# Earlier cache loads for the second attention layer, plus reordering around the layer boundary and in the attention loop

A Trainium2 kernel in raw Bass, reviewed for correctness before it was run.

## The reference

~~~python
import math
import jax, jax.numpy as jnp
from jax import lax
import numpy as np
D_MODEL = 1024
BATCH = 1
SEQ = 128
DEPTH = 2
DEC_BATCH = 1
DEC_SEQ = 512
PAST_LEN = 128
GRID_W = 64
Q_BLOCK = 128
EPS = 1e-6
ROPE_THETA = 10000.0
N_MLA = (DEPTH + 1) // 2
N_GQA = DEPTH // 2
MLA_HEADS = 16
MLA_NOPE = 64
MLA_ROPE = 32
MLA_V = 64
Q_LORA = 384
KV_LORA = 256
KV_DIM = KV_LORA + MLA_ROPE
MLA_SCALE = 1.0 / math.sqrt(MLA_NOPE + MLA_ROPE)
GQA_HEADS = 16
GQA_KV_HEADS = 4
GQA_GROUP = GQA_HEADS // GQA_KV_HEADS
GQA_HEAD_DIM = 64
GQA_SCALE = 1.0 / math.sqrt(GQA_HEAD_DIM)
N_GROUPS = 4
EXPERTS_PER_GROUP = 4
N_EXPERTS = N_GROUPS * EXPERTS_PER_GROUP
TOP_K = 2
EXPERT_FF = 256
kernel_name = "hybrid_mla_gqa_hmoe_diffusion_step"
def rms_norm(x, g):
    xf = x.astype(jnp.float32)
    y = xf * lax.rsqrt(jnp.mean(xf * xf, axis=-1, keepdims=True) + EPS)
    return (y * g.astype(jnp.float32)).astype(x.dtype)
def modulate(h, shift, scale):
    return h * (1 + scale[:, None, :]) + shift[:, None, :]
def axial_rope_tables(n_tokens, rot_dim, dtype):
    rows = n_tokens // GRID_W
    t = jnp.arange(rows * GRID_W)
    row = (t // GRID_W).astype(jnp.float32)
    col = (t % GRID_W).astype(jnp.float32)
    axis_dim = rot_dim // 2
    inv = jnp.power(ROPE_THETA, -jnp.arange(0, axis_dim, 2, dtype=jnp.float32) / axis_dim)
    ang = jnp.concatenate([row[:, None] * inv, col[:, None] * inv], axis=-1)
    return jnp.cos(ang).astype(dtype), jnp.sin(ang).astype(dtype)
def apply_rope(x, cos, sin):
    xp = x.reshape(x.shape[:-1] + (x.shape[-1] // 2, 2))
    x0, x1 = xp[..., 0], xp[..., 1]
    c = cos[None, :, None, :]
    s = sin[None, :, None, :]
    return jnp.stack([x0 * c - x1 * s, x0 * s + x1 * c], axis=-1).reshape(x.shape)
def block_attention(q, k, v, scale):
    B, Tq = q.shape[:2]
    nb = Tq // Q_BLOCK
    qb = q.reshape((B, nb, Q_BLOCK) + q.shape[2:]).swapaxes(0, 1)
    def one_block(qblk):
        s = jnp.einsum('bqhgd,bkhd->bhgqk', qblk, k).astype(jnp.float32) * scale
        p = jax.nn.softmax(s, axis=-1).astype(v.dtype)
        return jnp.einsum('bhgqk,bkhe->bqhge', p, v)
    out = lax.map(one_block, qb)
    return out.swapaxes(0, 1).reshape((B, Tq) + out.shape[3:])
def mla_project(h, w_dq, g_q, w_uq, w_dkv, g_kv):
    B, T, _ = h.shape
    q = (rms_norm(h @ w_dq, g_q) @ w_uq).reshape(B, T, MLA_HEADS, MLA_NOPE + MLA_ROPE)
    kv = h @ w_dkv
    c_kv = rms_norm(kv[..., :KV_LORA], g_kv)
    return q[..., :MLA_NOPE], q[..., MLA_NOPE:], c_kv, kv[..., KV_LORA:]
def mla_attend(q_nope, q_pe, keys, w_uk, w_uv, w_o):
    B, T = q_nope.shape[:2]
    q_lat = jnp.einsum('bthn,chn->bthc', q_nope, w_uk)
    q = jnp.concatenate([q_lat, q_pe], axis=-1)[:, :, None]
    k = keys[:, :, None, :]
    v = keys[:, :, None, :KV_LORA]
    o = block_attention(q, k, v, MLA_SCALE)[:, :, 0]
    o = jnp.einsum('bthc,chv->bthv', o, w_uv).reshape(B, T, MLA_HEADS * MLA_V)
    return o @ w_o
def gqa_project(h, w_qkv, g_q, g_k):
    B, T, _ = h.shape
    qkv = h @ w_qkv
    nq = GQA_HEADS * GQA_HEAD_DIM
    nk = GQA_KV_HEADS * GQA_HEAD_DIM
    q = rms_norm(qkv[..., :nq].reshape(B, T, GQA_HEADS, GQA_HEAD_DIM), g_q)
    k = rms_norm(qkv[..., nq:nq + nk].reshape(B, T, GQA_KV_HEADS, GQA_HEAD_DIM), g_k)
    v = qkv[..., nq + nk:].reshape(B, T, GQA_KV_HEADS, GQA_HEAD_DIM)
    return q, k, v
def gqa_attend(q, k, v, w_o):
    B, T = q.shape[:2]
    qg = q.reshape(B, T, GQA_KV_HEADS, GQA_GROUP, GQA_HEAD_DIM)
    o = block_attention(qg, k, v, GQA_SCALE).reshape(B, T, GQA_HEADS * GQA_HEAD_DIM)
    return o @ w_o
def hier_moe(h, w_group, b_group, w_exp, b_exp, w_gate, w_up, w_down):
    B, T, D = h.shape
    xt = h.reshape(B * T, D)
    N = xt.shape[0]
    g_prob = jax.nn.softmax((xt @ w_group).astype(jnp.float32) + b_group.astype(jnp.float32), axis=-1)
    g_w, g_idx = lax.top_k(g_prob, 1)
    e_logits = ((xt @ w_exp).astype(jnp.float32) + b_exp.astype(jnp.float32)).reshape(N, N_GROUPS, EXPERTS_PER_GROUP)
    idx = jnp.broadcast_to(g_idx[:, :, None], (N, 1, EXPERTS_PER_GROUP))
    e_in = jnp.take_along_axis(e_logits, idx, axis=1)[:, 0]
    e_val, e_idx = lax.top_k(e_in, TOP_K)
    e_w = jax.nn.softmax(e_val, axis=-1) * g_w
    expert_id = g_idx * EXPERTS_PER_GROUP + e_idx
    combine = jnp.sum(jax.nn.one_hot(expert_id, N_EXPERTS, dtype=jnp.float32) * e_w[..., None], axis=1)
    hid = jax.nn.silu(jnp.einsum('nd,edf->nef', xt, w_gate)) * jnp.einsum('nd,edf->nef', xt, w_up)
    hid = hid * combine[:, :, None].astype(hid.dtype)
    out = jnp.einsum('nef,efd->nd', hid, w_down)
    return out.reshape(B, T, D)
def setup_inputs(seed: int = 0) -> dict:
    key = jax.random.key(seed)
    ks = iter(jax.random.split(key, 40))
    f32 = jnp.float32
    D = D_MODEL
    def nrm(shape, scale):
        return scale * jax.random.normal(next(ks), shape, f32)
    def gain(shape):
        return 1.0 + 0.05 * jax.random.normal(next(ks), shape, f32)
    return {
        "x_prompt": nrm((BATCH, SEQ, D), 1.0),
        "x_sample": nrm((DEC_BATCH, DEC_SEQ, D), 1.0),
        "cache_mla": nrm((DEC_BATCH, N_MLA, PAST_LEN, KV_DIM), 1.0),
        "cache_gqa": nrm((DEC_BATCH, N_GQA, PAST_LEN, 2, GQA_KV_HEADS, GQA_HEAD_DIM), 1.0),
        "c": nrm((DEC_BATCH, D), 1.0),
        "c_ctx": nrm((D,), 1.0),
        "ada_w": nrm((DEPTH, D, 6 * D), 0.5 * D ** -0.5),
        "ada_b": nrm((DEPTH, 6 * D), 0.01),
        "norm_mix": gain((DEPTH, D)),
        "norm_ffn": gain((DEPTH, D)),
        "mla_w_dq": nrm((N_MLA, D, Q_LORA), D ** -0.5),
        "mla_q_norm": gain((N_MLA, Q_LORA)),
        "mla_w_uq": nrm((N_MLA, Q_LORA, MLA_HEADS * (MLA_NOPE + MLA_ROPE)), Q_LORA ** -0.5),
        "mla_w_dkv": nrm((N_MLA, D, KV_DIM), D ** -0.5),
        "mla_kv_norm": gain((N_MLA, KV_LORA)),
        "mla_w_uk": nrm((N_MLA, KV_LORA, MLA_HEADS, MLA_NOPE), KV_LORA ** -0.5),
        "mla_w_uv": nrm((N_MLA, KV_LORA, MLA_HEADS, MLA_V), KV_LORA ** -0.5),
        "mla_w_o": nrm((N_MLA, MLA_HEADS * MLA_V, D), (MLA_HEADS * MLA_V) ** -0.5),
        "gqa_w_qkv": nrm((N_GQA, D, (GQA_HEADS + 2 * GQA_KV_HEADS) * GQA_HEAD_DIM), D ** -0.5),
        "gqa_q_norm": gain((N_GQA, GQA_HEAD_DIM)),
        "gqa_k_norm": gain((N_GQA, GQA_HEAD_DIM)),
        "gqa_w_o": nrm((N_GQA, GQA_HEADS * GQA_HEAD_DIM, D), (GQA_HEADS * GQA_HEAD_DIM) ** -0.5),
        "moe_w_group": nrm((DEPTH, D, N_GROUPS), D ** -0.5),
        "moe_b_group": nrm((DEPTH, N_GROUPS), 0.01),
        "moe_w_expert": nrm((DEPTH, D, N_EXPERTS), D ** -0.5),
        "moe_b_expert": nrm((DEPTH, N_EXPERTS), 0.01),
        "moe_w_gate": nrm((DEPTH, N_EXPERTS, D, EXPERT_FF), D ** -0.5),
        "moe_w_up": nrm((DEPTH, N_EXPERTS, D, EXPERT_FF), D ** -0.5),
        "moe_w_down": nrm((DEPTH, N_EXPERTS, EXPERT_FF, D), EXPERT_FF ** -0.5),
        "final_norm": gain((D,)),
    }
def reference(x_prompt, x_sample, cache_mla, cache_gqa, c, c_ctx,
              ada_w, ada_b, norm_mix, norm_ffn,
              mla_w_dq, mla_q_norm, mla_w_uq, mla_w_dkv, mla_kv_norm, mla_w_uk, mla_w_uv, mla_w_o,
              gqa_w_qkv, gqa_q_norm, gqa_k_norm, gqa_w_o,
              moe_w_group, moe_b_group, moe_w_expert, moe_b_expert, moe_w_gate, moe_w_up, moe_w_down,
              final_norm):
    n_lat = x_sample.shape[1]
    cos_mla, sin_mla = axial_rope_tables(n_lat, MLA_ROPE, x_sample.dtype)
    cos_gqa, sin_gqa = axial_rope_tables(n_lat, GQA_HEAD_DIM, x_sample.dtype)
    xp, xs = x_prompt, x_sample
    mla_states, gqa_states = [], []
    for l in range(DEPTH):
        j = l // 2
        mod_p = (jax.nn.silu(c_ctx) @ ada_w[l] + ada_b[l])[None]
        mod_s = jax.nn.silu(c) @ ada_w[l] + ada_b[l]
        sh_a_p, sc_a_p, gt_a_p, sh_m_p, sc_m_p, gt_m_p = jnp.split(mod_p, 6, axis=-1)
        sh_a_s, sc_a_s, gt_a_s, sh_m_s, sc_m_s, gt_m_s = jnp.split(mod_s, 6, axis=-1)
        hp = modulate(rms_norm(xp, norm_mix[l]), sh_a_p, sc_a_p)
        hs = modulate(rms_norm(xs, norm_mix[l]), sh_a_s, sc_a_s)
        if l % 2 == 0:
            prm = (mla_w_dq[j], mla_q_norm[j], mla_w_uq[j], mla_w_dkv[j], mla_kv_norm[j])
            qn_p, qpe_p, ckv_p, kpe_p = mla_project(hp, *prm)
            keys_p = jnp.concatenate([ckv_p, kpe_p], axis=-1)
            mix_p = mla_attend(qn_p, qpe_p, keys_p, mla_w_uk[j], mla_w_uv[j], mla_w_o[j])
            mla_states.append(keys_p)
            qn_s, qpe_s, ckv_s, kpe_s = mla_project(hs, *prm)
            qpe_s = apply_rope(qpe_s, cos_mla, sin_mla)
            kpe_s = apply_rope(kpe_s[:, :, None], cos_mla, sin_mla)[:, :, 0]
            keys_s = jnp.concatenate([cache_mla[:, j], jnp.concatenate([ckv_s, kpe_s], axis=-1)], axis=1)
            mix_s = mla_attend(qn_s, qpe_s, keys_s, mla_w_uk[j], mla_w_uv[j], mla_w_o[j])
        else:
            q_p, k_p, v_p = gqa_project(hp, gqa_w_qkv[j], gqa_q_norm[j], gqa_k_norm[j])
            mix_p = gqa_attend(q_p, k_p, v_p, gqa_w_o[j])
            gqa_states.append(jnp.stack([k_p, v_p], axis=2))
            q_s, k_s, v_s = gqa_project(hs, gqa_w_qkv[j], gqa_q_norm[j], gqa_k_norm[j])
            q_s = apply_rope(q_s, cos_gqa, sin_gqa)
            k_s = apply_rope(k_s, cos_gqa, sin_gqa)
            k_all = jnp.concatenate([cache_gqa[:, j, :, 0], k_s], axis=1)
            v_all = jnp.concatenate([cache_gqa[:, j, :, 1], v_s], axis=1)
            mix_s = gqa_attend(q_s, k_all, v_all, gqa_w_o[j])
        xp = xp + gt_a_p[:, None, :] * mix_p
        xs = xs + gt_a_s[:, None, :] * mix_s
        moe_prm = (moe_w_group[l], moe_b_group[l], moe_w_expert[l], moe_b_expert[l],
                   moe_w_gate[l], moe_w_up[l], moe_w_down[l])
        hp = modulate(rms_norm(xp, norm_ffn[l]), sh_m_p, sc_m_p)
        hs = modulate(rms_norm(xs, norm_ffn[l]), sh_m_s, sc_m_s)
        xp = xp + gt_m_p[:, None, :] * hier_moe(hp, *moe_prm)
        xs = xs + gt_m_s[:, None, :] * hier_moe(hs, *moe_prm)
    y_prompt = rms_norm(xp, final_norm)
    y_sample = rms_norm(xs, final_norm)
    new_mla = jnp.stack(mla_states, axis=1)
    new_gqa = jnp.stack(gqa_states, axis=1)
    return (y_prompt, y_sample, new_mla, new_gqa)
_drawn_inputs = setup_inputs
def setup_inputs(seed=0):
    import zlib
    import numpy as np
    out = dict(_drawn_inputs(seed))
    spreads = {}
    factors = {'cache_mla': 4.451,
     'cache_gqa': 5.08,
     'ada_b': 3.662,
     'mla_q_norm': 8.0,
     'gqa_q_norm': 8.0,
     'moe_b_group': 5.744,
     'moe_b_expert': 8.0}
    for name, (base, spread) in spreads.items():
        noise = np.random.default_rng([zlib.crc32(name.encode()), seed]).standard_normal(out[name].shape)
        drawn = base * np.exp(spread * noise) if base else spread * noise
        out[name] = __import__('jax').numpy.asarray(drawn.astype(out[name].dtype))
    for name, factor in factors.items():
        out[name] = (out[name] * factor).astype(out[name].dtype)
    return out
~~~

## The kernel before

This version passed the check below.

Parts that the change does not touch are left out, as marked.

~~~python
from contextlib import ExitStack
import numpy as np
import concourse.bass as bass
from concourse import mybir
F32 = mybir.dt.float32
I32 = mybir.dt.int32
ALU = mybir.AluOpType
ACT = mybir.ActivationFunctionType
AX = mybir.AxisListType
ds = bass.ds
P = 128
D = 1024
KD = D // P
NTILE = 5
LAT = NTILE - 1
NKEYT = 6
KEYS = NKEYT * P
LKEYS = 5 * P
EPS = 1e-6
HEADS = 16
PAIR = HEADS // 2
NOPE, ROPE, VD = 64, 32, 64
QD = NOPE + ROPE
QL, KVL = 384, 256
KV = KVL + ROPE
KVH, HD = 4, 64
NG, EPG = 4, 4
NE = NG * EPG
NR = NG + NE
FF = 256
TOK = NTILE * P
PAIRS = 2 * TOK
SLOT_TILES = (PAIRS - NE) // P + NE
GRID_W = 64
BANK = 512
SLOT = 4096
NSLOT = 4
PER_PAIR = 2 * NTILE
STEPS = PAIR * PER_PAIR
ADA_G = 4
ADA_Q = P // ADA_G
AW = 384
ADA_N = 6 * D // AW
ADA_START = 6
PART_ROWS = ((0, 2 * KD), (2 * KD, 6 * KD))
KCH, QCH = KEYS // 2, TOK // 2
MAKES = ("k", "k", "q", "q", "q", "q")
MAKE_AT = (0, 1, 3, 6, 7, 8)
ADA_AT = (2, 9)
PROMPT_AT = 4
NQ, NK = HEADS * HD, KVH * HD
SCALE = (QD ** -0.5, HD ** -0.5)
ROUNDS = (SLOT_TILES - 2) // 2
LOOPED = 2 * ROUNDS
MASKED = -3.0e38
C_ID, C_ONE, C_TRI, C_CM = 0, P, 2 * P, 3 * P
C_SM = C_CM + LAT * ROPE
C_CG = C_SM + LAT * ROPE
C_SG = C_CG + LAT * HD
C_CQ = C_SG + LAT * HD
C_R4 = C_CQ + TOK
C_TI = C_R4 + NG
C_RND = C_TI + SLOT_TILES
C_OV = C_RND + ROUNDS
C_END = C_OV + NTILE
MODC = 4 * KD
STATS = {"mix0": (0, 0), "ffn0": (1, 1), "mix1": (2, 6), "ffn1": (3, 9), "end": (4, 14)}
VB_COND, VB_QN, VB_END = 0, 16, 19
# ... lines 69 to 74 left out
RING = NSLOT * SLOT
ARENA = RING + 28032
G_KEYS = LKEYS // 2 + P
R_SH = 0
R_EX = R_SH + NTILE * (NG + 1)
R_W = R_EX + NTILE * (NG + 1)
R_FREE = R_W + 2 * NTILE
R_M = R_FREE + NTILE * (NG + NE + NG + NE + 2 * EPG + 4 + NG + 2 * EPG + 2 * NE)
def program(nc, ctx, A, O):
    def sb(name, cols, dt=F32):
        return ctx.enter_context(nc.sbuf_tensor(name, [P, cols], dt))
# ... lines 86 to 88 left out
    def S(name, layer=None):
        key = name if layer is None else f"{name}_{layer}"
        if key not in sems:
            sems[key] = ctx.enter_context(nc.semaphore(key))
        return sems[key]
    const = sb("const", C_END)
    X = sb("X", NTILE * D)
# ... lines 96 to 102 left out
    ssq, rstd, st = sb("ssq", NTILE), sb("rstd", NTILE), sb("st", 2 * NTILE)
    hst, hsum, hinv = sb("hst", HEADS), sb("hsum", HEADS), sb("hinv", HEADS)
    pst = sb("pst", 3 * (HEADS + KVH))
    arena = sb("arena", ARENA)
    expert, slot_i = sb("expert", SLOT_TILES, I32), sb("slot_i", 2 * NTILE, I32)
    rounds = sb("rounds", 2, I32)
    ps = ctx.enter_context(nc.psum_tensor("ps", [P, 8 * BANK], F32))
    slots = nc.dram_tensor("slot_rows", (SLOT_TILES * P, D), F32).ap()
    modraw = [nc.dram_tensor(f"mod_raw{l}", (ADA_G, 2, 6 * D), F32).ap() for l in range(2)]
    modrow = [nc.dram_tensor(f"mod_rows{l}", (2, 6, D), F32).ap() for l in range(2)]
    ident, ones, tri = const[:, C_ID:C_ID + P], const[:, C_ONE:C_ONE + P], const[:, C_TRI:C_TRI + P]
    def bank(b, n=BANK, at=0):
        return ps[:, b * BANK + at:b * BANK + at + n]
    def ring(at, n):
        return arena[:, at:at + n]
    def ar(at, n):
        return arena[:, RING + at:RING + at + n]
    def xt(t):
        return X[:, t * D:(t + 1) * D]
    w_wo0, w_wo1, w_uq = ring(0, SLOT), ring(SLOT, SLOT), ring(SLOT, 6144)
    ada_slot = (ring(10240, KD * AW), ring(13312, KD * AW), ring(0, KD * AW), ring(3072, KD * AW))
    gate_a = ring(10240, 2 * D)
    y_rows = ring(0, NTILE * D)
    w_dq, w_dkv, w_uk, w_uv = ar(0, KD * QL), ar(3072, KD * KV), ar(15232, 2 * D), ar(19008, 2 * D)
    m_key, m_ql, m_rope, kvn_row = ar(17280, NKEYT * KV), ar(25216, 2 * QL), ar(25984, 2 * ROPE), ar(9216, KVL)
    x_junk, m_junk = ar(13312, D), ar(5376, QL + KVL)
    m_V, m_kT, m_qT = ar(0, NKEYT * D), ar(6144, 4 * KEYS), ar(9216, 4 * TOK)
    m_ckvT, m_qlT = ar(11776, 2 * KEYS), ar(13312, 3 * TOK)
    g_qT, g_V, g_kT = ar(0, HEADS * TOK), ar(10240, NKEYT * NK), ar(15872, KVH * G_KEYS)
    g_qk, g_a, g_b, g_cache = ar(17664, 2 * (NQ + NK)), ar(20224, NQ + NK), ar(21504, NQ + NK), ar(22784, NK)
    xn = [lambda t, o=o: ar(o + (t % 2) * D, D) for o in (21120, 23040)]
    hT = [lambda t, o=o: ar(o + (2 + t % 2) * D, D) for o in (21120, 23040)]
    Pb = (ar(17280, 2 * LKEYS), ar(17664, 2 * LKEYS))
    PT = (ar(18560, 4 * LKEYS), ar(18944, 4 * LKEYS))
    oT = (ar(21120, PAIR * TOK), ar(21504, PAIR * TOK))
    mod_raw = (ar(26624, AW), ar(26624 + AW, AW))
    modg, zeros = ar(27392, ADA_G * P), ar(27904, P)
    vecb = modg[:, 0:P]
    e_h, e_hT, e_junk, e_r, e_row = ar(0, NTILE * D), ar(6144, 2 * D), ar(8192, D), ar(9216, 1600), ar(11776, 4 * D)
    gate_m, norm_row = ar(11776, 2 * D), ar(13824, D)
    e_xs, e_xsT = ar(17280, 2 * D), ar(19328, 2 * D)
    e_sil, e_hid, e_hidT, e_y = ar(21376, 2 * FF), ar(21888, 2 * FF), ar(22400, 2 * FF), ar(22912, 2 * D)
    e_g = [ar(2 * D * b, 2 * D) for b in range(4)]
    w_pair = e_r[:, R_W:R_W + 2 * NTILE]
    def step(s):
        m, r = divmod(s, PER_PAIR)
        it, odd = divmod(r, 2)
        return m, it, 2 * m + odd, P if it == 0 else LKEYS
    def pbuf(l, s, n):
        return Pb[l][:, (s % 2) * LKEYS:(s % 2) * LKEYS + n]
    def ptbuf(l, s, n):
        return PT[l][:, (s % 4) * LKEYS:(s % 4) * LKEYS + n]
    def scores(s, keys):
        at = (s % 2) * 2 * BANK
        return split(ps[:, at:at + 2 * BANK], 2)[:, :, 0:keys // 2] if keys > P else split(ps[:, at:at + keys], 1)
    def g_keys_of(j):
        if j == NKEYT - 1:
            return ((0, LKEYS // 2, P, 0),)
        half = LKEYS // 2
# ... lines 162 to 222 left out
    def _(sp):
        def load(sem, dst, src, cols, off=0):
# ... lines 225 to 227 left out
            ha = (kk + 1) // 2
            sp.dma_start(w[:, 0:ha], src[:, 0:ha, off:off + cols]).then_inc(sem, 16)
            sp.dma_start(w[:, ha:kk], src[:, ha:kk, off:off + cols]).then_inc(sem, 16)
        def load_ada(j):
            if j >= 4:
                sp.wait_ge(S("ada_made"), j - 3 if j < ADA_START else j - 1)
            load(ada_landed(j)[0], ada_at(j), A["ada_w"][j // ADA_N], AW, (j % ADA_N) * AW)
        def load_gu(l, t, e):
            s = place[("gu", l, t)][0]
            w = split(ring(s * SLOT, SLOT), KD)
            for m, name in enumerate(("moe_w_gate", "moe_w_up")):
                src = A[name][l][ds(e, 1)].rearrange("e (k p) n -> p (e k) n", p=P)
                sp.dma_start(w[:, :, m * FF:(m + 1) * FF], src).then_inc(S(f"ring_landed{s}"), 16)
        def load_dn(l, t, e):
            s = place[("dn", l, t)][0]
            w = split(ring(s * SLOT, 2 * D), 2)
            src = A["moe_w_down"][l][ds(e, 1)].rearrange("e (k p) n -> p (e k) n", p=P)
            for k in range(2):
                sp.dma_start(w[:, k:k + 1], src[:, k:k + 1]).then_inc(S(f"ring_landed{s}"), 16)
        def load_rows(l, t, u, used=None):
            if used is not None:
                sp.wait_ge(S("xs_used", l), used)
            sp.dma_start(e_xs[:, (u % 2) * D:(u % 2 + 1) * D], slots[ds(t * P, P), :]).then_inc(S(f"xs_landed{u % 2}", l), 16)
        def expert_of(t):
            return sp.value_load(expert[0:1, ds(t, 1)], min_val=0, max_val=NE - 1)
        def experts(l):
            R = rounds_needed(sp, l)
# ... lines 255 to 257 left out
            load_dn(l, 0, e)
            sp.wait_ge(S("rows_scattered", l), 16 * 2 * NTILE)
            load_rows(l, 0, 0)
            load_rows(l, 1, 1)
            load_rows(l, 2, 0, 1)
            def turn(t, u, before=None):
                e, e_next = expert_of(t), expert_of(t + 1)
                sp.wait_ge(S("gu_done", l), t)
                load_gu(l, u + 1, e_next)
                if u + 2 < SLOT_TILES:
                    load_rows(l, t + 2, u, t + 1)
                if u >= 2:
                    sp.wait_ge(S("y_done", l), t - 1 if before is None else before)
                load_dn(l, u, e)
            turn(1, 1)
            with sp.Fori(1, ROUNDS) as i:
                with sp.If(i < R):
                    for u in range(2):
                        turn(i * 2 + u, u + 2)
            before = sp.value_load(rounds[0:1, 1:2], min_val=1, max_val=LOOPED - 1)
            for t in range(LOOPED, SLOT_TILES - 1):
                turn(R * 2 + (t - LOOPED), t, before if t == LOOPED else R * 2 + (t - LOOPED - 1))
            e = expert_of(R * 2 + (SLOT_TILES - 1 - LOOPED))
            sp.wait_ge(S("y_done", l), R * 2 + (SLOT_TILES - 2 - LOOPED))
            load_dn(l, SLOT_TILES - 1, e)
            return R
        def after_experts(name, R):
            s, _, n = place[name]
            kind, l, t = order[n - NSLOT]
            sp.wait_ge(S("gu_done" if kind == "gu" else "y_done", l), R * 2 + (t - LOOPED + 1))
            sp.nop().then_inc(S("slots_used"), 1)
            with sp.Fori(0, ROUNDS) as i:
                with sp.If(i >= R):
                    sp.nop().then_inc(S(f"ring_landed{s}"), 32)
            return S(f"ring_landed{s}")
        for j in range(ADA_START):
            load_ada(j)
        load(S("dq_landed"), w_dq, A["mla_w_dq"][0], QL)
        load(S("dkv_landed"), w_dkv, A["mla_w_dkv"][0], KV)
        load(S("uk_landed"), w_uk, A["mla_w_uk"], D)
        load(S("uv_landed"), w_uv, A["mla_w_uv"], D)
        sp.wait_ge(S("ada_made"), 4)
        load(S("uq_landed"), w_uq, A["mla_w_uq"], HEADS * P)
        load(S("wo_landed", 0), w_wo0, A["mla_w_o"][0], BANK, 0)
        for j in range(ADA_START, ADA_START + 2 * PAIR):
            load_ada(j)
        sp.wait_ge(S("made"), len(MAKES) * PAIR)
        load(S("wo_landed", 0), w_wo1, A["mla_w_o"][0], BANK, BANK)
        R = experts(0)
        for b in range(3):
            sem = after_experts((f"qkv{b}", 1, 0), R)
            load(sem, slot_of((f"qkv{b}", 1, 0), SLOT), A["gqa_w_qkv"][0], BANK, b * BANK)
        sem = after_experts(("gwo0", 1, 0), R)
        load(sem, slot_of(("gwo0", 1, 0), SLOT), A["gqa_w_o"][0], BANK, 0)
        sp.wait_ge(S("projected", 1), NTILE)
        load(S("wo_landed", 1), w_wo0, A["gqa_w_o"][0], BANK, BANK)
        for j in range(ADA_START + 2 * PAIR, 2 * ADA_N):
            load_ada(j)
        experts(1)
        for t in range(NTILE):
            sp.wait_ge(S("y_ready"), t + 1)
            dst = O[0][0] if t == 0 else O[1][0, (t - 1) * P:t * P, :]
            sp.dma_start(dst, y_rows[:, t * D:(t + 1) * D]).then_inc(S("results_stored"), 16)
        sp.wait_ge(S("results_stored"), 16 * NTILE)
    @block.gpsimd
    def _(pool):
        pool.memset(zeros, 0.0).then_inc(S("zero_made"), 1)
        pool.wait_ge(S("zero_made"), 1)
        pool.wait_ge(S("turned_out", 0), NKEYT)
        for t in range(SLOT_TILES):
            pool.dma_start(split_rows(slots[t * P:(t + 1) * P, :]), bmid(zeros, KD)).then_inc(S("table_zeroed"), 16)
        pool.wait_ge(S("table_zeroed"), 16 * SLOT_TILES)
        for l in range(2):
            pool.wait_ge(S("routed", l), 1)
            for t in range(NTILE):
                for c in range(2):
                    pool.indirect_dma_start(
                        slots, bass.IndirectOffsetOnAxis(ap=slot_i[:, 2 * t + c:2 * t + c + 1], axis=0),
                        e_h[:, t * D:(t + 1) * D], None).then_inc(S("rows_scattered", l), 16)
            pool.wait_ge(S("rows_scattered", l), 16 * 2 * NTILE)
            pool.wait_ge(S("last_stored"), 32 * (l + 1))
# ... lines 339 to 347 left out
    def _(act):
# ... lines 349 to 393 left out
        def scale(l, t):
            if t == 0:
                act.wait_ge(S("weighted"), l + 1)
            act.wait_ge(S(f"gathered{t % 4}"), 32 * (2 * l + t // 4 + 1 if t % 4 == 0 else l + 1))
            a = e_g[t % 4][:, 0:D]
            act.activation(a, a, ACT.Copy, scale=w_pair[:, t:t + 1]).then_inc(S("scaled"), 1)
        def heads(l, hook):
            g = l * STEPS
            for s in range(STEPS + 2):
                if s >= 2:
                    j = s - 2
# ... lines 405 to 408 left out
                    act.activation(ptbuf(l, j, keys), ps[:, 4 * BANK:4 * BANK + keys], ACT.Copy).then_inc(S("pt_ready"), 1)
                if s < STEPS:
                    keys = step(s)[3]
                    act.wait_ge(S("max_ready"), g + s + 1)
                    b = s % HEADS
                    act.activation(split(pbuf(l, s, keys), 2 if keys > P else 1), scores(s, keys), ACT.Exp, bias=hst[:, b:b + 1],
                                   accum_out=hsum[:, b:b + 1]).then_inc(S("exp_ready"), 1)
                    hook(l, *divmod(s, PER_PAIR))
        def key_out(m, c):
            act.wait_ge(S("made"), len(MAKES) * m + c + 1)
            at = (2 * m % 4) * KEYS + c * KCH
            act.activation(m_kT[0:NOPE, at:at + KCH], bank(7, KCH)[0:NOPE], ACT.Copy).then_inc(S("made_even"), 1)
        def hook(l, m, r):
            if l == 0 and m + 1 < PAIR and r < 2:
                key_out(m + 1, r)
# ... lines 424 to 433 left out
                for v in range(2):
                    rows_in(gate_a[:, v * D:(v + 1) * D], l, 2, v, S("gates_a", l))
                for v in range(2):
                    for n, c in ((0, 4), (1, 3)):
                        rows_in(e_row[:, (2 * v + n) * D:(2 * v + n + 1) * D], l, c, v, S("rows_e", l))
                act.dma_start(split(rw[:], KD)[:, :, 0:NG], A["moe_w_group"][l].rearrange("(k p) n -> p k n", p=P))\
                    .then_inc(S("router_landed", l), 16)
                act.dma_start(split(rw[:], KD)[:, :, NG:NR], A["moe_w_expert"][l].rearrange("(k p) n -> p k n", p=P))\
                    .then_inc(S("router_landed", l), 16)
        def experts(l):
            def hT_out(t):
                act.wait_ge(S("h_turned", l), t + 1)
                if t >= 2:
                    act.wait_ge(S("logits", l), t - 1)
                act.activation(e_hT[:, (t % 2) * D:(t % 2 + 1) * D], ps[:, 0:D], ACT.Copy).then_inc(S("hT_out", l), 1)
            for t in range(NTILE):
                if t >= 1:
                    hT_out(t - 1)
                act.wait_ge(S("mix_out"), NTILE * l + t + 1)
                square(t, e_junk)
                root(f"ffn{l}", t, t + 1, t)
            hT_out(NTILE - 1)
            act.wait_ge(S("shifted", l), 1)
            act.activation(r_ex, r_sh, ACT.Exp).then_inc(S("r_exp", l), 1)
            if l == 0:
                mod_fetch(1, 0)
            act.wait_ge(S("h_ready", l), NTILE)
            for v in range(2):
                rows_in(gate_m[:, v * D:(v + 1) * D], l, 5, v, S("gates_m", l))
            def sil(t, u):
                act.wait_ge(S("gu_done", l), t + 1)
                act.activation(e_sil[:, (u % 2) * FF:(u % 2 + 1) * FF], bank(2 + u % 2, FF), ACT.Silu).then_inc(S("sil_ready", l), 1)
            def y_out(t, u, r, last=False):
                act.wait_ge(S("y_done", l), t + 1)
                act.wait_ge(S(f"y_stored{u % 2}", l), r * 16 + 16)
                y = e_y[:, (u % 2) * D:(u % 2 + 1) * D]
                act.activation(y, ps[:, 6 * BANK:8 * BANK], ACT.Copy).then_inc(S("y_out", l), 1)
                act.wait_ge(S("y_out", l), t + 2)
                stored = S("last_stored") if last else S(f"y_stored{u % 2}", l)
                act.dma_start(slots[ds(t * P, P), :], y).then_inc(stored, 16)
            act.drain().then_inc(S("y_out", l), 1)
            for b in range(2):
                act.drain().then_inc(S(f"y_stored{b}", l), 16)
            R = rounds_needed(act, l)
            sil(0, 0)
            with act.Fori(0, ROUNDS) as i:
                with act.If(i < R):
                    for u in range(2):
                        sil(i * 2 + (u + 1), u + 1)
                        y_out(i * 2 + u, u, i)
            for k in range(SLOT_TILES - LOOPED):
                if k + 1 < SLOT_TILES - LOOPED:
                    sil(R * 2 + (k + 1), k + 1)
                y_out(R * 2 + k, k, R + k // 2, k >= SLOT_TILES - LOOPED - 2)
        r_sh, r_ex = e_r[:, R_SH:R_SH + NTILE * (NG + 1)], e_r[:, R_EX:R_EX + NTILE * (NG + 1)]
        mod_out(0)
        act.wait_ge(S("inputs"), 16 * len(inputs))
        for t in range(NTILE):
            square(t, x_junk)
# ... lines 493 to 519 left out
            else:
                turned_m(t - 1)
        turned_m(NTILE - 1)
        act.wait_ge(S("state_stored", 0), 16)
        def values_out(j):
            act.wait_ge(S("v_made"), j + 1)
            act.activation(m_V[:, j * D:(j + 1) * D], ps[:, 0:2 * BANK], ACT.Copy).then_inc(S("v_even"), 1)
        for c in range(2):
            key_out(0, c)
            values_out(2 * c)
        values_out(4)
        heads(0, hook)
        experts(0)
        def square_g(t):
            act.wait_ge(S("combined", 0), t + 1)
            square(t, e_junk)
        scale(0, 0)
        scale(0, 1)
        square_g(0)
        root("mix1", 0, 1)
        scale(0, 2)
        square_g(1)
        root("mix1", 1, 2, 1)
        scale(0, 3)
        square_g(2)
        scale(0, 4)
        square_g(3)
        square_g(4)
        root("mix1", 2, NTILE, 2)
        act.dma_start(g_V[:, 0:NK], A["cache_gqa"][0, 0, :, 1].rearrange("t h d -> t (h d)")).then_inc(S("cache_landed"), 16)
        act.dma_start(g_cache, A["cache_gqa"][0, 0, :, 0].rearrange("t h d -> t (h d)")).then_inc(S("cache_landed"), 16)
        def turned_g(t):
            j = t if t > 0 else 5 if t == 0 else 0
            act.wait_ge(S("turned", 1), t + 2)
            if t >= 0:
                for half in range(2):
                    for odd in range(2):
                        q_of = split(g_qT[half * HD:(half + 1) * HD], HEADS)[:, odd::2, t * P:(t + 1) * P]
                        act.activation(q_of, split(ps[odd * HD:(odd + 1) * HD, 5 * BANK:7 * BANK], 8), ACT.Copy, scale=SCALE[1])
            for half, at, n, start in g_keys_of(j):
                last = act.activation(split(g_kT[half * HD:(half + 1) * HD, :], KVH)[:, :, at:at + n],
                                      split(bank(7)[0:HD, :], KVH)[:, :, start:start + n], ACT.Copy)
            last.then_inc(S("turned_out", 1), 1)
        turned_g(-1)
        for t in range(NTILE):
            act.wait_ge(S("projected", 1), t + 1)
            if t >= 2:
                act.wait_ge(S("turned", 1), t)
            act.activation(g_qk[:, (t % 2) * (NQ + NK):(t % 2 + 1) * (NQ + NK)], ps[:, 2 * BANK:2 * BANK + NQ + NK], ACT.Copy)
            j = t if t > 0 else 5
            act.activation(g_V[:, j * NK:(j + 1) * NK], bank(4, NK, NK), ACT.Copy).then_inc(S("proj_out", 1), 1)
            act.wait_ge(S("proj_mean", 1), t + 1)
            act.activation(pst[:, 40:60], pst[:, 20:40], ACT.Sqrt).then_inc(S("proj_root", 1), 1)
            if t == 0:
                act.wait_ge(S("qk_ready"), 1)
                act.dma_start(O[3][0, 0, :, 0].rearrange("t h d -> t (h d)"), g_qk[:, NQ:NQ + NK]).then_inc(S("state_stored", 1), 16)
                act.wait_ge(S("proj_out", 1), 1)
                act.dma_start(O[3][0, 0, :, 1].rearrange("t h d -> t (h d)"), g_V[:, 5 * NK:6 * NK]).then_inc(S("state_stored", 1), 16)
            else:
                turned_g(t - 1)
# ... lines 580 to 582 left out
        act.wait_ge(S("turned_out", 1), NKEYT)
        heads(1, hook)
        experts(1)
        act.dma_start(norm_row, A["final_norm"].unsqueeze(0).broadcast_to([P, D])).then_inc(S("final_landed"), 16)
# ... lines 587 to 595 left out
    def _(dve):
# ... lines 597 to 601 left out
        def modulation(l, part):
# ... lines 603 to 614 left out
            if part == 0:
                dve.wait_ge(S("mod_turned"), l + 1)
                nc.vector.tensor_copy(modc[:, MODC * l:MODC * (l + 1)], bank(4, MODC)).then_inc(S("mod_cols"), 1)
                settle()
        def row_stats(name, a, b, batch=0):
# ... lines 620 to 625 left out
        def norm(l, t):
            if t >= 2:
                dve.wait_ge(S("n_turned", l), t - 1)
            nc.vector.tensor_scalar(xn[l](t), xt(t), rstd[:, t:t + 1], None, ALU.mult).then_inc(S("xn_ready", l), 1)
        def mod_cols(l, t):
            v = 0 if t == 0 else 1
            dve.wait_ge(S("n_turned", l), t + 1)
# ... lines 633 to 653 left out
        def latent_out(l, m):
            dve.wait_ge(S("pv_done"), (l * PAIR + m) * NTILE + NTILE)
            nc.vector.tensor_copy(oT_block(l, m, 1, LAT), bank(6)).then_inc(S("oT_latent"), 1)
        def heads(l, hook):
            g = l * STEPS
            for s in range(STEPS + 1):
                if s < STEPS:
                    b = s % HEADS
                    dve.wait_ge(S("scored"), g + s + 1)
                    nc.vector.tensor_reduce(hst[:, b:b + 1], scores(s, step(s)[3]), AX.XY, ALU.max, negate=True)\
                        .then_inc(S("max_ready"), 1)
                if s >= 1:
# ... lines 666 to 670 left out
                    nc.vector.tensor_scalar(pbuf(l, j, keys), pbuf(l, j, keys), hinv[:, b:b + 1], None, ALU.mult)\
                        .then_inc(S("p_ready"), 1)
                if s < STEPS:
                    hook(l, *divmod(s, PER_PAIR))
            latent_out(l, PAIR - 1)
        def key_out(m, c):
# ... lines 677 to 679 left out
        def query_out(m, i):
# ... lines 681 to 683 left out
            nc.vector.tensor_tensor(m_qT[:, at:at + QCH], bank(7, QCH), const[:, C_CQ + c * QCH:C_CQ + (c + 1) * QCH], ALU.mult)\
                .then_inc(S("made_out"), 1)
        def hook(l, m, r):
            if l == 0 and m + 1 < PAIR and r in MAKE_AT:
                i = MAKE_AT.index(r)
# ... lines 689 to 725 left out
        def post_g(t):
            W = NQ + NK
            qk = g_qk[:, (t % 2) * W:(t % 2 + 1) * W]
            heads_ = HEADS + KVH
            dve.wait_ge(S("proj_out", 1), t + 1)
            nc.vector.tensor_tensor(g_a, qk, qk, ALU.mult)
            settle()
            nc.vector.tensor_reduce(pst[:, 0:20], split(g_a, heads_), AX.X, ALU.add)
            settle()
            nc.vector.tensor_scalar(pst[:, 20:40], pst[:, 0:20], 1.0 / HD, EPS, ALU.mult, ALU.add).then_inc(S("proj_mean", 1), 1)
# ... lines 736 to 739 left out
            settle()
            nc.vector.tensor_tensor(split(qk[:, 0:NQ], HEADS), split(qk[:, 0:NQ], HEADS), bmid(qkn_row[:, 0:HD], HEADS), ALU.mult)
            last = nc.vector.tensor_tensor(split(qk[:, NQ:W], KVH), split(qk[:, NQ:W], KVH), bmid(qkn_row[:, HD:2 * HD], KVH),
                                           ALU.mult)
            if t > 0:
                at = (t - 1) * HD
                settle()
                nc.vector.tensor_tensor(split(g_a, heads_), split(qk, heads_), bmid(const[:, C_CG + at:C_CG + at + HD], heads_), ALU.mult)
                nc.vector.tensor_tensor(split(g_b, heads_), split(qk, heads_), bmid(const[:, C_SG + at:C_SG + at + HD], heads_), ALU.mult)
                settle()
                out = split(qk, W // 2)
                last = rope(out[..., 0], out[..., 1], split(g_a, W // 2), split(g_b, W // 2))
            last.then_inc(S("qk_ready"), 1)
            settle()
        def projection(l, post):
            for t in range(NTILE):
                if t + 2 < NTILE:
                    norm(l, t + 2)
                if t + 1 < NTILE:
                    mod_cols(l, t + 1)
                post(t)
        norm(0, 0)
        norm(0, 1)
        modulation(0, 0)
        mod_cols(0, 0)
        projection(0, post_m)
        def values_out(j):
# ... lines 767 to 777 left out
        values_out(5)
        heads(0, hook)
        def routing(l):
            r4 = const[:, C_R4:C_R4 + NG]
# ... lines 782 to 863 left out
            op(nc.vector.reciprocal(w_pair[:, 0:T5], den))
            op(nc.vector.tensor_tensor(w_pair[:, T5:], w_pair[:, 0:T5], ex[:, T5 * NG:], ALU.mult)).then_inc(S("weighted"), 1)
            settle()
        def experts(l):
# ... lines 868 to 893 left out
            R = rounds_needed(dve, l)
            with dve.Fori(0, ROUNDS) as i:
                with dve.If(i < R):
                    for u in range(2):
                        hidT(i * 2 + u, u)
                        xsT(i * 2 + (u + 2), u)
                        hid(i * 2 + (u + 1), u + 1)
            for k in range(SLOT_TILES - LOOPED):
                hidT(R * 2 + k, k)
                if k + 2 < SLOT_TILES - LOOPED:
                    xsT(R * 2 + (k + 2), k)
                if k + 1 < SLOT_TILES - LOOPED:
                    hid(R * 2 + (k + 1), k + 1)
        def combine(l, t):
            if t == 0:
                dve.wait_ge(S("gates_m", l), 32)
            dve.wait_ge(S("scaled"), NTILE * l + t + 1)
            a, b = e_g[t % 4][:, 0:D], e_g[t % 4][:, D:2 * D]
            v = 0 if t == 0 else 1
            nc.vector.scalar_tensor_tensor(a, b, w_pair[:, NTILE + t:NTILE + t + 1], a, ALU.mult, ALU.add)
            settle()
            nc.vector.tensor_tensor(a, a, gate_m[:, v * D:(v + 1) * D], ALU.mult)
            settle()
            nc.vector.tensor_tensor(xt(t), xt(t), a, ALU.add).then_inc(S("combined", l), 1)
        def final(t):
            row_stats("end", t, t + 1, t)
            nc.vector.scalar_tensor_tensor(y_rows[:, t * D:(t + 1) * D], xt(t), rstd[:, t:t + 1], norm_row, ALU.mult, ALU.mult)\
                .then_inc(S("y_ready"), 1)
        experts(0)
        combine(0, 0)
        combine(0, 1)
        row_stats("mix1", 0, 1)
        norm(1, 0)
        row_stats("mix1", 1, 2, 1)
        norm(1, 1)
        combine(0, 2)
        mod_cols(1, 0)
        combine(0, 3)
        combine(0, 4)
        row_stats("mix1", 2, NTILE, 2)
        projection(1, post_g)
        heads(1, hook)
        experts(1)
        dve.wait_ge(S("final_landed"), 16)
        combine(1, 0)
        for t in range(NTILE):
            if t + 1 < NTILE:
                combine(1, t + 1)
            final(t)
    @block.tensor
    def _(pe):
        mm = nc.tensor.matmul
        def turn(out, in_, rows=P):
            return nc.tensor.transpose(out, in_, ident[0:rows, 0:rows])
        pe.wait_ge(S("first_inputs"), 16 * len(first_inputs))
        turn(bank(4, VB_END), vecb[0:VB_END], VB_END).then_inc(S("cols_turned"), 1)
        def ada(j):
            c = cond[:].rearrange("p (v k) -> p k v", v=2)
            pe.wait_ge(*ada_landed(j))
            if 2 <= j < ADA_START:
                pe.wait_ge(S("ada_out"), j - 1)
            w = split(ada_at(j), KD)
            for r in range(KD // ADA_G):
                for g in range(ADA_G):
                    k = ADA_G * r + g
                    last = mm(ada_bank(j)[ADA_Q * g:ADA_Q * g + 2, :], c[:, k], w[:, k], start=r == 0, stop=r == KD // ADA_G - 1)
# ... lines 960 to 981 left out
        def mix(l, it):
            halves = (w_wo0, w_wo1) if l == 0 else (slot_of(("gwo0", 1, 0), SLOT), w_wo0)
            if it == 0:
# ... lines 985 to 988 left out
                pe.wait_ge(S("oT_prompt"), (l + 1) * PAIR)
                pe.wait_ge(S("pt_ready"), (l + 1) * STEPS)
            if it >= 2:
                pe.wait_ge(S("mix_out"), l * NTILE + it - 1)
# ... lines 993 to 1005 left out
        def heads(l, score, v_of, hook):
            g = l * STEPS
            def pair(p, half):
                m, it = divmod(p, NTILE)
                blocks, first = (1, 5) if it == 0 else (LKEYS // P, 0)
                js = (range(0, (blocks + 1) // 2), range((blocks + 1) // 2, blocks))[half]
                if half == 0:
                    pe.wait_ge(S("pt_ready"), g + 2 * p + 2)
                    if it == 0:
                        spare_free(l, m, PROMPT_AT)
                    if m and it == 1:
                        pe.wait_ge(S("oT_latent"), l * PAIR + m)
                for j in js:
                    for odd in range(2):
                        last = mm(oT_out(it)[VD * odd:VD * (odd + 1)], v_of(2 * m + odd, first + j),
                                  ptbuf(l, 2 * p + odd, blocks * P)[:, j * P:(j + 1) * P], start=j == 0, stop=j == blocks - 1)
                if js and js[-1] == blocks - 1:
                    last.then_inc(S("pv_done"), 1)
            for s in range(STEPS + 4):
                if s < STEPS:
                    if s >= 2:
                        pe.wait_ge(S("exp_ready"), g + s - 1)
                    score(s).then_inc(S("scored"), 1)
                if 0 <= s - 2 < STEPS:
                    j = s - 2
                    keys = step(j)[3]
                    pe.wait_ge(S("p_ready"), g + j + 1)
                    if j:
                        pe.wait_ge(S("pt_ready"), g + j)
                    for k in range(keys // P):
                        last = turn(ps[:, 4 * BANK + k * P:4 * BANK + (k + 1) * P], pbuf(l, j, keys)[:, k * P:(k + 1) * P])
                    last.then_inc(S("p_turned"), 1)
                if s >= 4:
                    pair((s - 4) // 2, s % 2)
                if s < STEPS:
                    hook(l, *divmod(s, PER_PAIR))
        pe.wait_ge(S("cond_ready"), 1)
        pe.wait_ge(S("parts_cleared"), 1)
        for j in range(ADA_START):
            ada(j)
        def turn_keys_m(t):
            j = t if t > 0 else 5 if t == 0 else 0
            if t >= 0:
                pe.wait_ge(S("proj_out", 0), t + 1)
                pe.wait_ge(S("turned_out", 0), t + 1)
                for m in range(3):
                    turn(bank(4, P, m * P), m_ql[:, (t % 2) * QL + m * P:(t % 2) * QL + (m + 1) * P])
            key = m_key[:, j * KV:(j + 1) * KV]
            for m in range(2):
                turn(bank(5, P, m * P), key[:, m * P:(m + 1) * P])
            turn(ps[0:ROPE, 5 * BANK + 2 * P:5 * BANK + 3 * P], key[:, KVL:KV]).then_inc(S("turned", 0), 1)
        def turn_keys_g(t):
            W = NQ + NK
            if t >= 0:
                pe.wait_ge(S("qk_ready"), t + 1)
                pe.wait_ge(S("turned_out", 1), t + 1)
                for m in range(8):
                    turn(ps[:, 5 * BANK + m * P:5 * BANK + (m + 1) * P], g_qk[:, (t % 2) * W + m * P:(t % 2) * W + (m + 1) * P])
                k = g_qk[:, (t % 2) * W + NQ:(t % 2 + 1) * W]
            else:
                pe.wait_ge(S("cache_landed"), 32)
                k = g_cache
            for h in range(KVH):
                last = turn(ps[0:HD, 7 * BANK + h * P:7 * BANK + (h + 1) * P], k[:, h * HD:(h + 1) * HD])
            last.then_inc(S("turned", 1), 1)
# ... lines 1071 to 1115 left out
        def score_m(s):
            m, it, h, keys = step(s)
            if s == 0:
                pe.wait_ge(S("v_even"), NKEYT // 2)
                pe.wait_ge(S("v_odd"), NKEYT // 2)
            if s % PER_PAIR == 0:
                pe.wait_ge(S("made_out"), len(MAKES) * (m + 1))
                pe.wait_ge(S("made_even"), 2 * (m + 1))
# ... lines 1124 to 1128 left out
            return last
        def hook(l, m, r):
            if l == 0 and m + 1 < PAIR and r in MAKE_AT:
                spare_free(l, m, r)
                make(m + 1, MAKE_AT.index(r))
            for j, at in zip(ada_in(l, m), ADA_AT):
                if r == at:
                    spare_free(l, m, r)
                    ada(j)
        heads(0, score_m, lambda h, j: m_V[:, j * D + h * VD:j * D + (h + 1) * VD], hook)
        def experts(l):
            def turn_h(t):
# ... lines 1141 to 1164 left out
            M = e_r[:, R_M:R_M + NTILE * NE]
# ... lines 1166 to 1171 left out
            R = rounds_needed(pe, l)
# ... lines 1173 to 1224 left out
        def score_g(s):
# ... lines 1226 to 1231 left out
            return last
        heads(1, score_g, lambda h, j: g_V[:, j * NK + (h // 4) * HD:j * NK + (h // 4 + 1) * HD], hook)
        experts(1)
def constants():
# ... lines 1236 to 1260 left out
def kernel(**inputs):
# ... lines 1262 to 1283 left out
    A = {n: nc.dram_tensor(f"in_{n}", x.shape, mybir.dt.from_np(x.dtype), kind="ExternalInput").ap() for n, x in lay.items()}
    shapes = ((1, P, D), (1, LAT * P, D), (1, 1, P, KV), (1, 1, P, 2, KVH, HD))
    O = [nc.dram_tensor(f"out_{i}", s, F32, kind="ExternalOutput").ap() for i, s in enumerate(shapes)]
# ... lines 1287 to 1291 left out
~~~

## The change

The change shortens the hand-over from the first mixture-of-experts block to the GQA layer. The cached GQA keys and values are fetched on the scalar queue during the expert phase, with `g_cache` moved to a free place in the arena, so the tensor engine need not wait for them later. The second QKV weight load is held back until the first gathered rows are in. Tile 0 is modulated before the remaining tiles are combined, and in the attention loop the spare-bank work is issued ahead of the value matmuls.

~~~diff
--- before.py
+++ after.py
@@ -128,9 +128,9 @@
     x_junk, m_junk = ar(13312, D), ar(5376, QL + KVL)
     m_V, m_kT, m_qT = ar(0, NKEYT * D), ar(6144, 4 * KEYS), ar(9216, 4 * TOK)
     m_ckvT, m_qlT = ar(11776, 2 * KEYS), ar(13312, 3 * TOK)
     g_qT, g_V, g_kT = ar(0, HEADS * TOK), ar(10240, NKEYT * NK), ar(15872, KVH * G_KEYS)
-    g_qk, g_a, g_b, g_cache = ar(17664, 2 * (NQ + NK)), ar(20224, NQ + NK), ar(21504, NQ + NK), ar(22784, NK)
+    g_qk, g_a, g_b, g_cache = ar(17664, 2 * (NQ + NK)), ar(20224, NQ + NK), ar(21504, NQ + NK), ar(14848, NK)
     xn = [lambda t, o=o: ar(o + (t % 2) * D, D) for o in (21120, 23040)]
     hT = [lambda t, o=o: ar(o + (2 + t % 2) * D, D) for o in (21120, 23040)]
     Pb = (ar(17280, 2 * LKEYS), ar(17664, 2 * LKEYS))
     PT = (ar(18560, 4 * LKEYS), ar(18944, 4 * LKEYS))
@@ -305,8 +305,10 @@
         load(S("wo_landed", 0), w_wo1, A["mla_w_o"][0], BANK, BANK)
         R = experts(0)
         for b in range(3):
             sem = after_experts((f"qkv{b}", 1, 0), R)
+            if b == 1:
+                sp.wait_ge(S("gathered0"), 32)
             load(sem, slot_of((f"qkv{b}", 1, 0), SLOT), A["gqa_w_qkv"][0], BANK, b * BANK)
         sem = after_experts(("gwo0", 1, 0), R)
         load(sem, slot_of(("gwo0", 1, 0), SLOT), A["gqa_w_o"][0], BANK, 0)
         sp.wait_ge(S("projected", 1), NTILE)
@@ -459,8 +461,12 @@
                 mod_fetch(1, 0)
             act.wait_ge(S("h_ready", l), NTILE)
             for v in range(2):
                 rows_in(gate_m[:, v * D:(v + 1) * D], l, 5, v, S("gates_m", l))
+            if l == 0:
+                act.wait_ge(S("weighted"), 1)
+            act.dma_start(g_V[:, 0:NK], A["cache_gqa"][0, 0, :, 1].rearrange("t h d -> t (h d)")).then_inc(S("cache_landed"), 16)
+            act.dma_start(g_cache, A["cache_gqa"][0, 0, :, 0].rearrange("t h d -> t (h d)")).then_inc(S("cache_landed"), 16)
             def sil(t, u):
                 act.wait_ge(S("gu_done", l), t + 1)
                 act.activation(e_sil[:, (u % 2) * FF:(u % 2 + 1) * FF], bank(2 + u % 2, FF), ACT.Silu).then_inc(S("sil_ready", l), 1)
             def y_out(t, u, r, last=False):
@@ -545,10 +551,8 @@
         scale(0, 4)
         square_g(3)
         square_g(4)
         root("mix1", 2, NTILE, 2)
-        act.dma_start(g_V[:, 0:NK], A["cache_gqa"][0, 0, :, 1].rearrange("t h d -> t (h d)")).then_inc(S("cache_landed"), 16)
-        act.dma_start(g_cache, A["cache_gqa"][0, 0, :, 0].rearrange("t h d -> t (h d)")).then_inc(S("cache_landed"), 16)
         def turned_g(t):
             j = t if t > 0 else 5 if t == 0 else 0
             act.wait_ge(S("turned", 1), t + 2)
             if t >= 0:
@@ -920,15 +924,15 @@
             nc.vector.scalar_tensor_tensor(y_rows[:, t * D:(t + 1) * D], xt(t), rstd[:, t:t + 1], norm_row, ALU.mult, ALU.mult)\
                 .then_inc(S("y_ready"), 1)
         experts(0)
         combine(0, 0)
-        combine(0, 1)
         row_stats("mix1", 0, 1)
         norm(1, 0)
+        mod_cols(1, 0)
+        combine(0, 1)
         row_stats("mix1", 1, 2, 1)
         norm(1, 1)
         combine(0, 2)
-        mod_cols(1, 0)
         combine(0, 3)
         combine(0, 4)
         row_stats("mix1", 2, NTILE, 2)
         projection(1, post_g)
@@ -1034,12 +1038,12 @@
                         pe.wait_ge(S("pt_ready"), g + j)
                     for k in range(keys // P):
                         last = turn(ps[:, 4 * BANK + k * P:4 * BANK + (k + 1) * P], pbuf(l, j, keys)[:, k * P:(k + 1) * P])
                     last.then_inc(S("p_turned"), 1)
+                if s < STEPS:
+                    hook(l, *divmod(s, PER_PAIR))
                 if s >= 4:
                     pair((s - 4) // 2, s % 2)
-                if s < STEPS:
-                    hook(l, *divmod(s, PER_PAIR))
         pe.wait_ge(S("cond_ready"), 1)
         pe.wait_ge(S("parts_cleared"), 1)
         for j in range(ADA_START):
             ada(j)
~~~

## The check

The check is the build for the chip, then a run in the instruction-level simulator with its race detector on. The run must end, and the outputs must be finite and agree with the reference within bounds. The ways it can end:

A. it passes
B. a data race: two accesses to the same memory (SBUF, PSUM or DRAM) that nothing orders, a PSUM bank conflict among them
C. a semaphore race: a wait that different increments can meet, or an increment or clear that is not ordered with a wait and can change what the wait sees
D. deadlock or hang: instructions wait on each other for ever, whether the build finds the cycle, the simulator stops, or the run times out
E. NaN or inf turns up in an output or on the way
F. wrong values: finite, but they differ from the reference by more than the check allows
G. a read of memory that was never written or still holds another tile's data, or an access out of bounds
H. the build refuses the kernel: no space, an operand or instruction that the hardware rules do not allow, or a check of the builder such as low-precision accumulation
I. the chip stops the program with an error

## The review, before the run

**Cache loads inside ScalarE's `experts(l)`.** This is the riskiest part.
- The function runs for both layers. Only the wait is guarded: `if l == 0: act.wait_ge(S("weighted"), 1)`. The two `act.dma_start` lines sit outside the guard, so they are issued again in layer 1 with no such wait.
- `g_V[:, 0:NK]` is `ar(10240, 256)`, columns 10240..10495. `e_r` is `ar(9216, 1600)`, columns 9216..10815. The DMA therefore writes `e_r[:, 1024:1280]`, which is router scratch.
- Layer 0 is ordered. `weighted` is incremented by the last instruction of `routing`, so the scratch is dead when the DMA starts. `w_pair` is `e_r[:, 50:60]` and is not touched.
- In layer 1, ScalarE has waited only for `shifted`, `h_ready` and what precedes them. `shifted` feeds the exponentials and needs only the group and top-two logits. The mask, ranks, slot positions and expert table should follow it on VectorE.
- Size of the scratch: `R_M` = 60 + 5·96 = 540, and the mask ends at 620. What follows is left out. Ranks (80), masked products (160), tile-count comparisons (80) and a 25×16 expert-table comparison (400) would pass column 1280, which fits the size of 1600.
- Nothing visible orders the layer 1 DMA against those VectorE accesses. `weighted` would have to reach 2 first.
- The remaining doubt is whether the hidden routing code uses those columns after `shifted`.

**`g_cache` at 14848..15103.**
- It overlaps the last row of `e_row` (14848..15871). `act.wait_ge(S("h_ready", l), NTILE)` precedes the DMA, so that row has been consumed. `gate_m` relies on the same order.
- `norm_row` ends at 14848, `g_kT` starts at 15872 and `g_V` ends at 11776. None overlaps.
- The layer 1 `e_row` loads come after ScalarE's `turned_g(-1)`, whose wait on `turned` covers the PE reads of `g_cache`. Safe.
- The layer 1 write to `g_cache` lands in dead space.

**`cache_landed`.** Layer 0 brings it to 32, which meets `pe.wait_ge(S("cache_landed"), 32)`. The repeated pair raises it to 64 after that wait has passed, and no other visible wait uses it. Safe.

**`weighted` wait in layer 0.** It needs `r_exp`, which ScalarE has already issued, and no later SiLU if the weights directly follow routing on VectorE. A cycle would need VectorE to wait for `sil_ready` first, which is unlikely.

**SP wait `gathered0 >= 32`.** The first two gathers supply 2·16. The tile 4 pair should come only after `e_g[0]` has been combined. The gathers need `last_stored`, and every expert weight load behind that has already been issued. No cycle.

**VectorE reorder.**
- `mod_cols(1, 0)` needs the turn of `xn[1](0)`, made ready by `norm(1, 0)` just before. It already preceded `combine(0, 3)`, so the PE turn cannot depend on the old, late cache load.
- `hT[1](0)` is 25088..26111, clear of `e_y` (ends at 24960) and `mod_raw` (starts at 26624).
- ScalarE issues `scale(0,0)`, `scale(0,1)`, `square_g(0)`, `root`. VectorE's new order waits on these without a cycle.

**PE hook before `pair`.**
- Bank 7 is used at r = 0, 1, 2, 3, 4, 6, 7, 8, 9. The prompt product falls on r = 4, where the hook does nothing, so the bank's order of use is unchanged.
- `pair` accumulates latents in bank 6. A `start` in bank 7 leaves bank 6 alone, since the Trainium skill's PSUM page confines the clearing to one bank and the written quadrants.
- At r = 3 the hook now precedes the last latent product of the previous head pair. A cycle through `latent_out` would need VectorE to drain the r = 0 or r = 1 item after it. Draining in the hook of the same r avoids it, but that code is hidden.

**Numerics and shapes.** Arithmetic and DMA shapes are unchanged.

Least trust: the unguarded layer 1 DMA into `g_V[:, 0:NK]`, over live `e_r`.

Chances: A 19%, B 66%, C 2%, D 7%, E 1%, F 3%, G 1%, H 1%, I 0%.

Forecast: B

## The result

The version failed with a data race.

~~~text
RaceCondition: Single-core race (core 0)
WRITE(arena) without proper synchronization with prior op WRITE(arena) that updates cache_landed to 48, but this WRITE only waited on cache_landed >= 32. The prior op is SDMA packets on HWDGE queue of Activation (qActDynamicHW) engines 0,1,2,3,4,5,6,7,8,9,10,11,12,13,14,15 (#138 on engine 0).
Prior Instruction I-2576 : ACT DMACopy out=[dt.float32@arena_set+26624:[[44416, 128], [1, 256]]] in=[dt.float32@in_cache_gqa_set+256:[[512, 128], [1, 256]]] queue=qActDynamicHW mode=Copy oob_is_err=True cce_op=AluOpType.bypass single_packet=False ant_dge_precooked=True  update:S[cache_landed]+=16
Current Instruction I-4591 : DVE TensorTensor wait:S[ranked_1]>=1 out=[dt.float32@arena_set+26793:[[44416, 128], [1, 80]]] in=[dt.float32@ps_set+1616:[[4096, 128], [1, 16], [0, 5]], dt.float32@const_set+1832:[[1837, 128], [0, 16], [1, 5]]] op=AluOpType.is_gt 
~~~

## The repair

A later version passed the same check. Against the failing version:

~~~diff
--- before.py
+++ after.py
@@ -458,20 +458,20 @@
             act.wait_ge(S("shifted", l), 1)
             act.activation(r_ex, r_sh, ACT.Exp).then_inc(S("r_exp", l), 1)
             if l == 0:
                 mod_fetch(1, 0)
             act.wait_ge(S("h_ready", l), NTILE)
             for v in range(2):
                 rows_in(gate_m[:, v * D:(v + 1) * D], l, 5, v, S("gates_m", l))
             if l == 0:
                 act.wait_ge(S("weighted"), 1)
-            act.dma_start(g_V[:, 0:NK], A["cache_gqa"][0, 0, :, 1].rearrange("t h d -> t (h d)")).then_inc(S("cache_landed"), 16)
-            act.dma_start(g_cache, A["cache_gqa"][0, 0, :, 0].rearrange("t h d -> t (h d)")).then_inc(S("cache_landed"), 16)
+                act.dma_start(g_V[:, 0:NK], A["cache_gqa"][0, 0, :, 1].rearrange("t h d -> t (h d)")).then_inc(S("cache_landed"), 16)
+                act.dma_start(g_cache, A["cache_gqa"][0, 0, :, 0].rearrange("t h d -> t (h d)")).then_inc(S("cache_landed"), 16)
             def sil(t, u):
                 act.wait_ge(S("gu_done", l), t + 1)
                 act.activation(e_sil[:, (u % 2) * FF:(u % 2 + 1) * FF], bank(2 + u % 2, FF), ACT.Silu).then_inc(S("sil_ready", l), 1)
             def y_out(t, u, r, last=False):
                 act.wait_ge(S("y_done", l), t + 1)
                 act.wait_ge(S(f"y_stored{u % 2}", l), r * 16 + 16)
                 y = e_y[:, (u % 2) * D:(u % 2 + 1) * D]
                 act.activation(y, ps[:, 6 * BANK:8 * BANK], ACT.Copy).then_inc(S("y_out", l), 1)
                 act.wait_ge(S("y_out", l), t + 2)
~~~

## Why

The fault is a pair of DMAs outside the guard that protects them. In ScalarE's `experts(l)` the change added `if l == 0: act.wait_ge(S("weighted"), 1)`. Below it, at function level, stand the two `act.dma_start` lines into `g_V[:, 0:NK]` and `g_cache`. ScalarE calls `experts(0)` and `experts(1)`, so the pair is issued twice, and the second time nothing holds it back from the router scratch.

**Addresses.** `RING` is 4·4096 = 16384. `g_V` starts at `ar(10240, ...)`, so `g_V[:, 0:NK]` is arena columns 26624..26879. The tool's prior write is the same place: `arena_set+26624`, 256 columns. `e_r` is `ar(9216, 1600)`, arena columns 25600..27199.

The tool's current write, `arena_set+26793` with 80 columns, is `e_r[:, 1193:1273]` and lies wholly inside the DMA's target. Its second input starts at `const_set+1832`, which is `C_OV`, and its operation is `is_gt` over 16 by 5. With its wait on `ranked_1`, that fits the router's table building on VectorE, whose code is left out.

**Counts.** Layer 0's pair brings `cache_landed` to 16 and then 32. Layer 1's first DMA, the one into `g_V`, brings it to 48. That is the "updates cache_landed to 48" of the message. The only wait on it in the printed code is `pe.wait_ge(S("cache_landed"), 32)`, so all that VectorE can have learned is `>= 32`.

**Order of events in layer 1.**
- ScalarE waits for `shifted`, issues the exponentials, waits for `h_ready`, fetches the `gate_m` rows and issues the DMA.
- The conflicting VectorE instruction waits for `ranked_1`, so it belongs to layer 1's routing.
- Neither side waits for the other. ScalarE does not wait for `weighted` to reach 2 before it issues the DMA, and VectorE does not wait for the DMA.

In layer 0 the guard orders the two. `weighted` is incremented by the last printed operation of the routing code, so the scratch should be finished when the DMA starts; the repaired version keeps this wait and passed.

**The repair.** It indents both `act.dma_start` lines under `if l == 0:`. Layer 1 then issues no cache load, and layer 0's load keeps its wait. This cures the fault and does not merely quiet the check: the write that clashed no longer exists. Layer 1's pair was also useless, since the PE's wait for 32 is met by layer 0 and the GQA heads are over before ScalarE issues it, after its waits for `mix_out` and `h_ready`.

Of the two lines, the `g_V` one removes the reported race. No message names the `g_cache` one. Its columns, 14848..15103 counted from `RING`, lie outside `e_r`, and by the printed layout they are free by then. Moving it removes a needless transfer.

The new place of `g_cache`, the `gathered0` wait on SP, the earlier `mod_cols(1, 0)` and the hook before `pair` are not touched by the repair. The repaired version passed with them, so they did not cause this failure.

**Not settled.** The lines that read the scratch at `e_r[:, 1193:1273]` are left out, so which table would have been spoiled is not shown. Keeping the layer 1 DMAs behind `weighted >= 2` should also order the `g_V` write, but that is not run.

## On a chip

On a chip the harm would depend on timing: if the DMA lands after VectorE has written the scratch and before it is read, cached value rows replace routing comparisons and the tables built from them can be wrong. This rests on the code, which gives both writers the same bytes, and on the Trainium skill's "DMA: Bandwidth & Descriptors", by which only the completion semaphore's full count tells that data has landed. No chip run is shown.

## The review in hindsight

The review named the fault and forecast the right letter. The deciding step was to read the indentation: "Only the wait is guarded". It then placed `g_V[:, 0:NK]` over `e_r[:, 1024:1280]` and asked what orders the second call. "Nothing visible orders the layer 1 DMA against those VectorE accesses" is what the tool reported.

One item of its estimate of the left-out scratch also fits. It listed "tile-count comparisons (80)" among what follows the mask, and the conflicting instruction is an 80-column `is_gt` inside the DMA target it gave. The rest of that estimate is not shown.

Its judgement that the second `g_cache` write "lands in dead space" is not contradicted by the message, which names only the `g_V` DMA; the repair removed that write, so the message does not settle it. The other points it weighed, namely the `gathered0` wait, the VectorE reorder and the PE hook order, stayed in the version that passed.

## What to carry to other kernels

When a load is moved into a function that is called once per layer, list every call and check that the wait and the transfer sit under the same condition. A wait guarded for one layer does not hold back the transfer that is issued in the other. Where buffers are views of one arena, turn the target into absolute columns and compare them with everything live at each call. A semaphore that counts higher than any wait asks for may be a sign that a transfer runs more often than intended.
